# A change to a kernel

A Trainium2 kernel in Tile for eight cores. Each change is traced through the code before it is run; then its result is given, and at the end why.

## The inputs

From the reference program:

~~~python
D_MODEL = 2048
BATCH = 1
SEQ = 256
DEPTH = 1
CHUNK = 64
N_META = 16
CONV_WIDTH = D_MODEL // 2
CONV_GROUPS = 8
CONV_KERNEL = 31
HEAD_DIM = 128
N_DELTA_HEADS = (D_MODEL // 2) // HEAD_DIM
DELTA_WIDTH = N_DELTA_HEADS * HEAD_DIM
SHORT_CONV = 4
MIX_WIDTH = CONV_WIDTH + DELTA_WIDTH
N_GROUPS = 4
EXPERTS_PER_GROUP = 8
N_EXPERTS = N_GROUPS * EXPERTS_PER_GROUP
TOP_K = 2
D_EXPERT = 512
EPS = 1e-6
IN_COLS = 2 * CONV_WIDTH + 4 * DELTA_WIDTH + 2 * N_DELTA_HEADS
kernel_name = 'hybrid_conformer_deltanet_hmoe'
_drawn_inputs = setup_float32
def setup_float32(seed: int = 0) -> dict:
    key = jax.random.key(0)
    ks = jax.random.split(key, 24)
    f32 = jnp.float32
    def nrm(k, shape, scale):
        return jax.random.normal(k, shape, f32) * scale
    dt = jnp.exp(jax.random.uniform(ks[9], (DEPTH, N_DELTA_HEADS), f32, math.log(1e-3), math.log(1e-1)))
    return {
        'x': nrm(ks[0], (BATCH, SEQ, D_MODEL), 1.0),
        'meta': nrm(ks[1], (N_META, D_MODEL), 1.0),
        'attn_norm': 1.0 + nrm(ks[2], (DEPTH, D_MODEL), 0.02),
        'w_in': nrm(ks[3], (DEPTH, D_MODEL, IN_COLS), D_MODEL ** -0.5),
        'conv_dw_w': nrm(ks[4], (DEPTH, CONV_KERNEL, CONV_WIDTH), CONV_KERNEL ** -0.5),
        'conv_dw_b': nrm(ks[5], (DEPTH, CONV_WIDTH), 0.02),
        'conv_ln_g': 1.0 + nrm(ks[6], (DEPTH, CONV_WIDTH), 0.02),
        'conv_ln_b': nrm(ks[7], (DEPTH, CONV_WIDTH), 0.02),
        'short_conv_w': nrm(ks[8], (DEPTH, SHORT_CONV, 3 * DELTA_WIDTH), SHORT_CONV ** -0.5),
        'a_log': jnp.log(jax.random.uniform(ks[10], (DEPTH, N_DELTA_HEADS), f32, 1.0, 16.0)),
        'dt_bias': dt + jnp.log(-jnp.expm1(-dt)),
        'delta_norm_g': 1.0 + nrm(ks[11], (DEPTH, HEAD_DIM), 0.02),
        'w_out': nrm(ks[12], (DEPTH, MIX_WIDTH, D_MODEL), MIX_WIDTH ** -0.5),
        'ffn_norm': 1.0 + nrm(ks[13], (DEPTH, D_MODEL), 0.02),
        'w_group': nrm(ks[14], (DEPTH, D_MODEL, N_GROUPS), D_MODEL ** -0.5),
        'b_group': nrm(ks[15], (DEPTH, N_GROUPS), 0.01),
        'w_router': nrm(ks[16], (DEPTH, D_MODEL, N_EXPERTS), D_MODEL ** -0.5),
        'b_router': nrm(ks[17], (DEPTH, N_EXPERTS), 0.01),
        'w_gate': nrm(ks[18], (DEPTH, N_EXPERTS, D_MODEL, D_EXPERT), D_MODEL ** -0.5),
        'w_up': nrm(ks[19], (DEPTH, N_EXPERTS, D_MODEL, D_EXPERT), D_MODEL ** -0.5),
        'w_down': nrm(ks[20], (DEPTH, N_EXPERTS, D_EXPERT, D_MODEL), D_EXPERT ** -0.5),
        'final_norm': 1.0 + nrm(ks[21], (D_MODEL,), 0.02),
    }
def setup_float32(seed=0):
    import zlib
    import numpy as np
    out = dict(_drawn_inputs(seed))
    spreads = {}
    factors = {'attn_norm': 3.403,
     'conv_ln_g': 12.531,
     'conv_ln_b': 24.536,
     'delta_norm_g': 3.714,
     'ffn_norm': 2.875,
     'b_group': 177.141,
     'b_router': 5.294,
     'final_norm': 21.144,
     'conv_dw_b': 3.368}
    for name, (base, spread) in spreads.items():
        noise = np.random.default_rng([zlib.crc32(name.encode()), seed]).standard_normal(out[name].shape)
        drawn = base * np.exp(spread * noise) if base else spread * noise
        out[name] = jnp.asarray(drawn.astype(out[name].dtype))
    for name, factor in factors.items():
        out[name] = (out[name] * factor).astype(out[name].dtype)
    return out
def setup_inputs():
    return {k: jnp.asarray(v).astype(jnp.bfloat16) for k, v in setup_float32(0).items()}
~~~

## The kernel

This version passes the check below. Parts that the changes do not touch are left out, as marked.

~~~python
import numpy as np
import ml_dtypes
from concourse import mybir
import concourse.bass as bass
F32 = mybir.dt.float32
F16 = mybir.dt.float16
BF16 = mybir.dt.bfloat16
I32 = mybir.dt.int32
U32 = mybir.dt.uint32
ACT = mybir.ActivationFunctionType
ALU = mybir.AluOpType
AX = mybir.AxisListType
ALL8 = [list(range(8))]
S8 = ("core_a", "core_b", "hbm")
EPS = 1e-6
C = 128
NOSYNC = mybir.DependencyInfo(mybir.DependencyClass.NoSync, mybir.DependencyReason.DATA)
SYNC = mybir.DependencyInfo(mybir.DependencyClass.Sync, mybir.DependencyReason.DATA)
def input_shard_spec():
    return {
        "conv_dw_w": (None, None, S8),
        "conv_dw_b": (None, S8),
        "conv_ln_g": (None, S8),
        "conv_ln_b": (None, S8),
        "w_router": (None, S8, None),
        "w_group": (None, S8, None),
        "a_log": (None, S8),
        "dt_bias": (None, S8),
        "w_out": (None, None, S8),
    }
def kernel(tc, ins, outs):
# ... lines 32 to 36 left out
    pid_dve = nc.vector.partition_id()
    def bc(ap, shape):
        return ap.broadcast_to(shape)
    ptab = nc.inline_tensor((1.0 * np.arange(8)).astype(np.float32).reshape(8, 1), name="pidtab")
    cst = tc.alloc_tile_pool(name="cst", bufs=1)
    wpool = tc.alloc_tile_pool(name="wpool", bufs=7)
    late = tc.alloc_tile_pool(name="late", bufs=1)
    ptp = tc.alloc_tile_pool(name="ptp", bufs=2, space=bass.MemoryType.PSUM)
    pmm = tc.alloc_tile_pool(name="pmm", bufs=4, space=bass.MemoryType.PSUM)
    pbk = tc.alloc_tile_pool(name="pbk", bufs=2, space=bass.MemoryType.PSUM)
    mx = tc.alloc_tile_pool(name="mx", bufs=1)
    def ps(shape, dt=F32, name="mm"):
        return pmm.tile(shape, dt, tag="mm", name=name)
    def pst_(shape, dt=F32, name="tp"):
        return ptp.tile(shape, dt, tag="tp", name=name)
    def slot16(name):
        return wpool.tile([128, 8192], BF16, tag="ws", name=name)
# ... lines 54 to 66 left out
    R_AN, R_SC = 0, 16
    R_FN, R_CW, R_CB, R_LG, R_LB, R_NG, R_FS = 28, 44, 75, 76, 77, 78, 79
    NV = 81
    vecA = mx.tile([16, 128], BF16, name="vecA")
    vecS = mx.tile([12, 128], BF16, name="vecS")
    warm2 = mx.tile([128, 512], BF16, name="warm2")
    w2_ = v.memset(warm2[:], 0.0)
    vecB = mx.tile([53, 128], BF16, name="vecB")
# ... lines 75 to 81 left out
    wbd = mx.tile([128, 16, 16], BF16, name="wbd")
    with nc.allow_non_contiguous_dma(reason="gate columns"):
        sy.dma_start(out=wbd[:], in_=ins["w_in"][0, :, 6144:6160].rearrange("(j p) c -> p j c", p=128))
    adt = cst.tile([128, 2], BF16, name="adt")
    GA, GB, Q, K, V, Z = range(6)
    def load_seg(sg):
        sy.dma_start(out=win[sg],
                     in_=ins["w_in"][0, :, bass.ds(pid_sp * 128 + 1024 * sg, 128)].rearrange("(j p) c -> p j c", p=128))
# ... lines 90 to 103 left out
    pidf = cst.tile([128, 1], F32, name="pidf")
    sy.dma_start(out=pidf[:], in_=ptab[bass.ds(pid_sp, 1), 0].partition_broadcast(128))
    wo = late.tile([128, 16, 256], BF16, tag="b8a", name="wo")
# ... lines 107 to 109 left out
    xres = late.tile([128, 2, 256], BF16, name="xres")
    sy.dma_start(out=xres[:], in_=ins["x"][0, :, bass.ds(pid_sp * 256, 256)].rearrange("(b p) d -> p b d", p=128))
    wrb = late.tile([128, 2, 36], BF16, name="wrb")
    sy.dma_start(out=wrb[:, :, 0:4], in_=ins["w_group"][0].rearrange("(j p) c -> p j c", p=128))
    sy.dma_start(out=wrb[:, :, 4:36], in_=ins["w_router"][0].rearrange("(j p) c -> p j c", p=128))
    biasb = late.tile([128, 36], BF16, name="biasb")
# ... lines 116 to 118 left out
    def wload(out_, in_, after=None):
        d = sy.dma_start(out=out_, in_=in_)
        k = 3 if deep[0] else 2
        if len(chain) >= k:
            tc.add_manual_dep(d.ins, chain[-k], SYNC, reason="bounded prefetch")
        if chain:
            tc.add_manual_dep(d.ins, chain[-1], NOSYNC, reason="order")
        if after is not None:
            tc.add_manual_dep(d.ins, after, SYNC, reason="exchange first")
        chain.append(d.ins.name)
    def load_gu(name, e, after=[None] * 4):
        w = slot16(f"{name}{e}")[:].rearrange("p (j f) -> p j f", j=16)
        for h in range(4):
            wload(w[:, 4 * h:4 * h + 4, :],
                  ins[name][0, bass.ds(pid_sp + 8 * e, 1), 512 * h:512 * h + 512, :].rearrange("o (j p) f -> p (o j) f", p=128), after[h])
        return w
    def load_dn(n):
        w = slot16(f"wd{n}")[:].rearrange("p (e j f) -> p e j f", e=4, j=4)
        for e in range(4):
            wload(w[:, e], ins["w_down"][0, bass.ds(pid_sp + 8 * e, 1), :, 512 * n:512 * n + 512].rearrange("o (j p) f -> p (o j) f", p=128))
        return w
    WG, WU = [None] * 4, [None] * 4
    WG[0] = load_gu("w_gate", 0)
    WU[0] = load_gu("w_up", 0)
    WG[1] = load_gu("w_gate", 1)
    last_pe = [None]
    def inorder(r):
        if last_pe[0] is not None:
            tc.add_manual_dep(r.ins, last_pe[0], NOSYNC, reason="PE order")
        last_pe[0] = r.ins.name
        return r
    def mm(out_, lhsT, rhs, start=True, stop=True):
        return inorder(pe.matmul(out_, lhsT=lhsT, rhs=rhs, start=start, stop=stop))
    def tr(out_, in_, ident):
        return inorder(pe.transpose(out_, in_, ident))
    def psb(shape, dt=F32, name="bk"):
        return pbk.tile(shape, dt, tag="bk", name=name)
    onef = cst.tile([128, 128], F32, name="onef")
    g.memset(onef[:], 1.0)
    idf = cst.tile([128, 128], F32, name="idf")
    idb = cst.tile([128, 128], BF16, name="idb")
    id16 = cst.tile([128, 128], F16, name="id16")
    for t_ in (idb, idf, id16):
        g.affine_select(out=t_[:], in_=onef[:], pattern=[[-1, 128]], compare_op=ALU.is_equal, fill=0.0, base=0, channel_multiplier=1)
    upf = cst.tile([128, 128], F32, name="upf")
    g.affine_select(out=upf[:], in_=onef[:], pattern=[[1, 128]], compare_op=ALU.is_ge, fill=0.0, base=0, channel_multiplier=-1)
    zf = mx.tile([128, 128], F32, tag="zt", bufs=1, name="zf")
    g.memset(zf[:], 0.0)
    neg = mx.tile([128, 128], F32, name="neg")
    g.affine_select(out=neg[:], in_=zf[:], pattern=[[1, 128]], compare_op=ALU.is_ge, fill=-1e30, base=0, channel_multiplier=-1)
    pos = mx.tile([128, 128], F32, name="pos")
    g.affine_select(out=pos[:], in_=zf[:], pattern=[[-1, 128]], compare_op=ALU.is_ge, fill=1e30, base=-1, channel_multiplier=1)
    bd = {b: mx.tile([128, 128], F16, name=f"bd{b}") for b in (16, 32, 64)}
    sel_tmp = mx.tile([128, 128], F32, tag="zt", bufs=1, name="sel_tmp")
# ... lines 173 to 178 left out
    bdsu = mx.tile([128, 128], F32, name="bdsu")
# ... lines 180 to 182 left out
    DM = {}
    for b, hi, lo in ((32, bd[32], bd[16]), (64, bd[64], bd[32])):
        DM[b] = mx.tile([128, 128], F16, name=f"dm{b}")
        g.tensor_tensor(out=DM[b][:], in0=lo[:], in1=hi[:], op=ALU.subtract)
    DM[128] = mx.tile([128, 128], F16, name="dm128")
    g.tensor_scalar(out=DM[128][:], in0=bd[64][:], scalar1=-1.0, scalar2=None, op0=ALU.add)
    nbd16 = mx.tile([128, 128], F16, name="nbd16")
    g.tensor_scalar(out=nbd16[:], in0=bd[16][:], scalar1=-1.0, scalar2=None, op0=ALU.mult)
    onem = cst.tile([128, 128], F32, name="onem")
    v.memset(onem[:], 1.0 / 128.0)
    oneb = cst.tile([128, 128], BF16, name="oneb")
    v.memset(oneb[:], 1.0)
    epst = cst.tile([128, 3], F32, name="epst")
    for k_, e_ in enumerate((EPS, EPS * EPS * 128.0, 4 * EPS)):
        v.memset(epst[:, k_:k_ + 1], e_)
    mhalf = cst.tile([128, 3], F32, name="mhalf")
    v.memset(mhalf[:], -0.5)
    def rsq(dst, src, scale, eps, shape, nm, after=None):
        x = cst.tile(shape, F32, name=nm + "x")
        i_ = v.tensor_scalar(out=x[:], in0=src, scalar1=scale, scalar2=eps, op0=ALU.mult, op1=ALU.add)
        if after is not None:
            tc.add_manual_dep(i_.ins, after.ins.name, NOSYNC, reason="order")
        return g.tensor_tensor(out=dst, in0=x[:], in1=mhalf[:, 0:shape[1]], op=ALU.pow)
    def rsq_wide(dst, p, eps):
        k = [EPS, EPS * EPS * 128.0, 4 * EPS].index(eps)
        return s.activation(out=dst, in_=p, func=ACT.Abs_reciprocal_sqrt, bias=epst[:, k:k + 1])
# ... lines 209 to 211 left out
    NPE = 11
    T_PE = list(range(0, NPE))
    T_DV = list(range(NPE, 24))
    T_PO = list(range(24, 31))
    s.preload_act_table_set("natural_log_exp_and_others")
    ss = mx.tile([128, 3], F32, name="ss")
# ... lines 218 to 221 left out
    tc.add_manual_dep(r0_.ins, w2_.ins.name, NOSYNC, reason="order")
    r1_ = s.activation(out=junk[:, 1, :], in_=xt[:, 1, :], func=ACT.Square, accum_out=ss[:, 2:3])
    vc = cst.tile([128, NV], F32, name="vc")
# ... lines 225 to 237 left out
        for jj in range(nj):
# ... lines 239 to 244 left out
    for j in range(16):
        if j in (7, 9, 11, 13, 15):
            prev_ = r1_ if j == 7 else last_uh
            last_uh = s.activation(out=uh[:, j, :], in_=pts[j], func=ACT.Copy, scale=vc[:, j:j + 1])
            tc.add_manual_dep(last_uh.ins, prev_.ins.name, NOSYNC, reason="order")
        else:
            prev_ = last_uv
            last_uv = v.tensor_scalar(out=uh[:, j, :], in0=pts[j], scalar1=vc[:, j:j + 1], scalar2=None, op0=ALU.mult)
            tc.add_manual_dep(last_uv.ins, prev_.ins.name, NOSYNC, reason="order")
    pvS_ = s.activation(out=vc[:, 16:28], in_=pvS[:], func=ACT.Copy)
    tc.add_manual_dep(pvS_.ins, last_uh.ins.name, NOSYNC, reason="order")
    rc = mx.tile([128, 3], F32, name="rc")
    rc_ = rsq(rc[:], ss[:], 1.0 / 2048, EPS, [128, 3], "r1", last_uv)
    for k in (4, 5, 6, 7, 8, 9, 10, 11, 0, 1, 2, 3):
        d_ = g.tensor_scalar(out=dsc[:, k, :], in0=idb[:], scalar1=vc[:, R_SC + k:R_SC + k + 1], scalar2=None, op0=ALU.mult)
        tc.add_manual_dep(d_.ins, rc_.ins.name, NOSYNC, reason="order")
    dr = mx.tile([128, 272], F32, tag="w1", bufs=1, name="dr")
# ... lines 262 to 264 left out
    OFF = [0, 16, 144]
# ... lines 266 to 272 left out
    def inproj(sg, two, p):
        for j in range(16):
            yield lambda j=j: mm(p[:], win[sg][:, j, :], uh[:, j, :], start=(j == 0), stop=(j == 15 and not two))
    def inproj_lo(sg, p):
        for j in range(16):
            yield lambda j=j: mm(p[:], win[sg][:, j, :], ul[:, j, :], start=False, stop=(j == 15))
    def run(it):
        for f in it:
            f()
# ... lines 282 to 298 left out
    bg = mx.tile([128, 3, 16], F32, name="bg")
    v.tensor_tensor(out=bg[:], in0=pbd[:], in1=bc(rc[:].unsqueeze(2), [128, 3, 16]), op=ALU.mult)
    adf = mx.tile([128, 2], F32, name="adf")
    tc.add_manual_dep(v.tensor_copy(adf[:], adt[:]).ins, last_dr.ins.name, NOSYNC, reason="order")
    bdt = mx.tile([128, 2, 3], F32, name="bdt")
    v.tensor_copy(bdt[:, 1, :], bg[:, :, bass.ds(pid_dve + 8, 1)].rearrange("p b c -> p (b c)"))
    v.tensor_scalar(out=bdt[:, 0, :], in0=bg[:, :, bass.ds(pid_dve, 1)].rearrange("p b c -> p (b c)"), scalar1=-80.0, scalar2=None, op0=ALU.max)
    m16 = mx.tile([128, 1], F32, name="m16")
    g.tensor_copy(m16[:], bd[16][:, 0:1])
    nega = mx.tile([128, 1], F32, name="nega")
    tc.add_manual_dep(s.activation(out=nega[:], in_=adf[:, 0:1], func=ACT.Exp).ins, last_uh.ins.name, NOSYNC, reason="order")
    t1 = mx.tile([128, 3], F32, name="t1")
    s.activation(out=t1[:], in_=bdt[:, 1, :], func=ACT.Abs, bias=adf[:, 1:2])
    t2 = mx.tile([128, 3], F32, name="t2")
    s.activation(out=t2[:], in_=t1[:], func=ACT.Exp, scale=-1.0)
    beta = mx.tile([128, 3], F32, name="beta")
    s.activation(out=beta[:], in_=bdt[:, 0, :], func=ACT.Exp, scale=-1.0)
    t3 = mx.tile([128, 3], F32, name="t3")
    ln_ = s.activation(out=t3[:], in_=t2[:], func=ACT.Ln, bias=1.0)
    def preload(name, after):
        i_ = s.preload_act_table_set(name)
        tc.add_manual_dep(i_.ins, after.ins.name, NOSYNC, reason="order")
        return i_
    preload("exp_and_others", ln_)
    gl = mx.tile([128, 3], F32, name="gl")
# ... lines 324 to 330 left out
    def short_pp(p, qi):
        pp = mx.tile([128, 275], F16, name=f"pp{qi}")
        g.memset(pp[:, 0:3], 0.0)
        v.tensor_tensor(out=pp[:, 3:275], in0=p[:], in1=rB[:], op=ALU.mult)
        return pp
    def short_conv(c, pp, qi):
        for k in range(4):
            yield lambda k=k: mm(c[:], dsc[:, 4 * qi + k, :], pp[:, k:k + 272], start=(k == 0), stop=(k == 3))
    def short_silu(c, qi):
        if qi != 1:
            y = mx.tile([128, 272], F16, name=f"y{qi}")
            s.activation(out=y[:], in_=c[:], func=ACT.Silu)
            return y
        th = mx.tile([128, 272], F32, tag="th", bufs=2, name=f"th{qi}")
        s.activation(out=th[:], in_=c[:], func=ACT.Tanh, scale=0.5)
        y = mx.tile([128, 272], F16, name=f"y{qi}")
        v.scalar_tensor_tensor(out=y[:], in0=th[:], scalar=1.0, in1=c[:], op0=ALU.add, op1=ALU.mult)
        return y
    res = {}
    UL = [12, 13, 14, 15] + list(range(12))
    def ul_part(j0, j1):
        for j in UL[j0:j1]:
            u_ = v.scalar_tensor_tensor(out=ul[:, j, :], in0=pts[j], scalar=vc[:, j:j + 1], in1=uh[:, j, :], op0=ALU.mult, op1=ALU.subtract)
            tc.add_manual_dep(u_.ins, last_uv.ins.name, SYNC, reason="order")
    def bulk_gen():
# ... lines 356 to 360 left out
        bB = mx.tile([128, 272], F32, name="bB")
# ... lines 362 to 364 left out
        aB = mx.tile([128, 272], F32, tag="w1", bufs=1, name="aB")
# ... lines 366 to 369 left out
        yhi = mx.tile([128, 286], BF16, name="yhi")
        ylo = mx.tile([128, 286], BF16, name="ylo")
        s.activation(out=yhi[:], in_=y32[:], func=ACT.Copy)
        g.tensor_tensor(out=ylo[:], in0=y32[:], in1=yhi[:], op=ALU.subtract)
        cb2 = mx.tile([128, 1], F32, name="cb2")
        v.tensor_scalar(out=cb2[:], in0=vc[:, R_CB:R_CB + 1], scalar1=2.0, scalar2=None, op0=ALU.mult)
        accD = mx.tile([128, 256], F32, name="accD")
        accP = mx.tile([128, 256], F32, name="accP")
        for i, k in enumerate(T_PO):
# ... lines 379 to 381 left out
            else:
                tmpP = mx.tile([128, 256], F32, tag="tmpP", bufs=2, name=f"tmpP{k}")
# ... lines 384 to 402 left out
        cv = mx.tile([128, 256], F32, tag="g1", bufs=4, name="cv")
# ... lines 404 to 410 left out
        cvc = mx.tile([128, 256], F32, tag="g1", bufs=4, name="cvc")
        v.tensor_tensor(out=cvc[:], in0=cv[:], in1=pmu[:], op=ALU.subtract)
        cs = mx.tile([128, 256], F32, tag="g1", bufs=4, name="cs")
# ... lines 414 to 423 left out
        zr = mx.tile([128, 256], F32, name="zr")
        v.tensor_tensor(out=zr[:], in0=pZ_[:, 16:272], in1=rB[:, 16:272], op=ALU.mult)
        zg = mx.tile([128, 256], F32, name="zg")
        s.activation(out=zg[:], in_=zr[:], func=ACT.Silu)
        res.update(zg=zg, cvc=cvc, pvr=pvr)
    def dv_taps(a, b):
        for i in range(a, b):
            k = T_DV[i]
            w = vc[:, R_CW + k:R_CW + k + 1]
            if i == 0:
                v.tensor_scalar(out=res["accD"][:], in0=res["y32"][:, k:k + 256], scalar1=w, scalar2=res["cb2"][:], op0=ALU.mult, op1=ALU.add)
            else:
                v.scalar_tensor_tensor(out=res["accD"][:], in0=res["y32"][:, k:k + 256], scalar=w, in1=res["accD"][:], op0=ALU.mult, op1=ALU.add)
    bulk = bulk_gen()
    def fill(n):
        for _ in range(n):
            f = next(bulk, None)
            if f is None:
                return
            f()
    pgc = pst_([128, 3], name="pgc")
    mm(pgc[:], upf[:], gl[:])
    gc = mx.tile([128, 3], F32, name="gc")
# ... lines 447 to 456 left out
    sqk = mx.tile([128, 272], BF16, name="sqk")
# ... lines 458 to 468 left out
    df = mx.tile([128, 3, 128], F32, tag="ua", bufs=1, name="df")
    v.tensor_tensor(out=df[:], in0=pgb[:], in1=bc(gc[:].unsqueeze(2), [128, 3, 128]), op=ALU.subtract)
    decT = xD[:, 0:384].rearrange("p (b c) -> p b c", b=3)
    decS = mx.tile([128, 3, 128], F32, name="decS")
    v.tensor_tensor(out=decS[:], in0=df[:], in1=bc(pos[:].unsqueeze(1), [128, 3, 128]), op=ALU.max)
    exps = [s.activation(out=decS[:], in_=decS[:], func=ACT.Exp, scale=-1.0)]
    kss = mx.tile([128, 3], F32, name="kss")
    v.tensor_scalar(out=kss[:], in0=pss[:], scalar1=4 * EPS, scalar2=None, op0=ALU.add)
    kr = mx.tile([128, 3], F32, name="kr")
    g.tensor_tensor(out=kr[:], in0=kss[:], in1=mhalf[:], op=ALU.pow)
    br2 = mx.tile([128, 3], F32, name="br2")
# ... lines 480 to 484 left out
    exps.append(s.activation(out=decT[:], in_=decT[:], func=ACT.Exp))
    egB = xD[:, 384:768].rearrange("p (b c) -> p b c", b=3)
    exps.append(s.activation(out=egB[:], in_=pgb[:], func=ACT.Exp))
    egc = mx.tile([128, 3], F32, name="egc")
    exps.append(s.activation(out=egc[:], in_=gc[:], func=ACT.Exp))
    kdc = mx.tile([128, 3], F32, name="kdc")
    kdc_ = s.activation(out=kdc[:], in_=df[:, :, 127], func=ACT.Exp)
    ld_ = preload("silu_and_others", kdc_)
    for x_ in exps:
        tc.add_manual_dep(ld_.ins, x_.ins.name, NOSYNC, reason="order")
    bgc = mx.tile([128, 3], F32, name="bgc")
    g.tensor_tensor(out=bgc[:], in0=br2[:], in1=egc[:], op=ALU.mult)
    hbeta = mx.tile([128, 3], F32, name="hbeta")
    g.tensor_tensor(out=hbeta[:], in0=beta[:], in1=kr[:], op=ALU.mult)
    DSm = {}
    for b in (32, 64, 128):
        DSm[b] = mx.tile([128, 2, 128], F16, name=f"DSm{b}")
# ... lines 502 to 504 left out
    P = mx.tile([128, 3, 128], F16, tag="P", bufs=3, name="P0")
# ... lines 506 to 510 left out
    Qm = mx.tile([128, 3, 128], F16, tag="Q", bufs=3, name="Q0")
    v.tensor_copy(Qm[:], pQT[:])
    Gs = mx.tile([128, 2, 128], F16, name="Gs")
    for b in range(2):
        s.activation(out=Gs[:, b], in_=pG[:, 1 + b, :], func=ACT.Copy, scale=br2[:, 1 + b:2 + b])
    E = {}
    for b in (32, 64, 128):
        E[b] = mx.tile([128, 2, 128], F16, name=f"E{b}")
# ... lines 519 to 522 left out
    kbg = mx.tile([128, 3, 128], F16, name="kbg")
    kd = mx.tile([128, 2, 128], F16, name="kd")
# ... lines 525 to 531 left out
    X = mx.tile([128, 3, 128], F16, tag="X", bufs=2, name="X1")
    v.tensor_tensor(out=X[:], in0=P[:], in1=idB, op=ALU.add)
    Zt = mx.tile([128, 3, 128], F16, tag="Z", bufs=2, name="Z1")
    v.tensor_tensor(out=Zt[:], in0=Qm[:], in1=idB, op=ALU.add)
    def mmn(p, lhs, rhs, n):
        for b in range(n):
            mm(p[:, b, :], lhs[:, b, :], rhs[:, b, :])
    def acc2(name, base, lhs, rhs, n):
        p = ps([128, n, 128], name=name)
        for b in range(n):
            mm(p[:, b, :], id16[:], base[:, b, :], start=True, stop=False)
            mm(p[:, b, :], lhs[:, b, :], rhs[:, b, :], start=False, stop=True)
        return p
    def upd(name, base, lhs, rhs, n):
        p = ps([128, n, 128], name=name)
        for b in range(n):
            mm(p[:, b, :], id16[:], base[:, b, :], start=True, stop=False)
            mm(p[:, b, :], lhs[:, b, :], rhs[:, b, :], start=False, stop=True)
        return p
    def square(st, P, Qm):
        pP = ps([128, 3, 128], name=f"pP{st}")
        mmn(pP, Qm, P, 3)
        pQ = ps([128, 3, 128], name=f"pQ{st}")
        mmn(pQ, P, Qm, 3)
        P2 = mx.tile([128, 3, 128], F16, tag="P", bufs=3, name=f"P{st + 1}")
        s.activation(out=P2[:], in_=pP[:], func=ACT.Copy)
        Q2 = mx.tile([128, 3, 128], F16, tag="Q", bufs=3, name=f"Q{st + 1}")
        v.tensor_copy(Q2[:], pQ[:])
        return P2, Q2
    def update(st, X, Zt, P, Qm):
        pX = upd(f"pX{st}", X, Qm, X, 3)
        X2 = mx.tile([128, 3, 128], F16, tag="X", bufs=2, name=f"X{st + 2}")
        v.tensor_copy(X2[:], pX[:])
        pZ = upd(f"pZ{st}", Zt, P, Zt, 3)
        Z2 = mx.tile([128, 3, 128], F16, tag="Z", bufs=2, name=f"Z{st + 2}")
        s.activation(out=Z2[:], in_=pZ[:], func=ACT.Copy)
        return X2, Z2
# ... lines 569 to 571 left out
    X, Zt = update(0, X, Zt, Pa, Qa)
    fill(2)
    Pc, Qc = square(2, Pb, Qb)
    X, Zt = update(1, X, Zt, Pb, Qb)
    fill(2)
    X, Zt = update(2, X, Zt, Pc, Qc)
    fill(8)
    ZM = Zt
    vn = mx.tile([128, 3, 128], F16, name="vn")
    vb = mx.tile([128, 3, 128], F16, name="vb")
    S = [None] * 2
    def meta_state():
# ... lines 584 to 595 left out
        S[0] = mx.tile([128, 128], F16, name="S0")
        s.activation(out=S[0][:], in_=pS0[:], func=ACT.Copy)
    X = X[:, 1:3, :]
    Zt = Zt[:, 1:3, :]
    for i, b in enumerate((32, 64, 128)):
        pp_ = ps([128, 2, 128], name=f"pp{b}")
        mmn(pp_, E[b], Zt, 2)
        Pp = mx.tile([128, 2, 128], F16, tag="Pp", bufs=2, name=f"Pp{b}")
# ... lines 604 to 610 left out
        Zn = mx.tile([128, 2, 128], F16, tag="Zn", bufs=2, name=f"Zn{b}")
        v.tensor_copy(Zn[:], pz[:])
        if b != 128:
# ... lines 614 to 616 left out
            Xn = mx.tile([128, 2, 128], F16, tag="Xn", bufs=2, name=f"Xn{b}")
            s.activation(out=Xn[:], in_=px[:], func=ACT.Copy)
            X = Xn[:]
# ... lines 620 to 628 left out
    ZT = [ZM[:, 0, :], Zt[:, 0, :], Zt[:, 1, :]]
# ... lines 630 to 632 left out
    nwT = mx.tile([128, 2, 128], F16, name="nwT")
# ... lines 634 to 638 left out
    intraT = mx.tile([128, 2, 128], F16, name="intraT")
    v.tensor_tensor(out=intraT[:], in0=pqk[:], in1=decT[:, 1:3, :], op=ALU.mult)
    qdT = mx.tile([128, 2, 128], F16, name="qdT")
    g.tensor_tensor(out=qdT[:], in0=yq[:, 16:272].rearrange("p (b t) -> p b t", b=2), in1=egB[:, 1:3, :], op=ALU.mult)
    qsq = mx.tile([128, 256], BF16, name="qsq")
    s.activation(out=qsq[:], in_=yq[:, 16:272], func=ACT.Square, scale=float(np.sqrt(128.0 * EPS)))
    fill(3)
    for b in (1, 2):
# ... lines 647 to 651 left out
        if b == 1:
            pst1 = ps([128, 128], name="pS1")
            mm(pst1[:], kd[:, 1, :], vn[:, 1, :])
            S[1] = mx.tile([128, 128], F16, name="S1")
# ... lines 656 to 662 left out
    def conv_tail():
        cvc, pvr = res["cvc"], res["pvr"]
        cr = mx.tile([128, 256], F32, tag="g1", bufs=4, name="cr")
        rsq_wide(cr[:], pvr[:], 4 * EPS)
        v.tensor_tensor(out=cvc[:], in0=cvc[:], in1=cr[:], op=ALU.mult)
        m32 = mx.tile([128, 256], F32, tag="g1", bufs=4, name="m32")
        s.activation(out=m32[:], in_=cvc[:], func=ACT.Silu, scale=vc[:, R_LG:R_LG + 1], bias=vc[:, R_LB:R_LB + 1])
        v.tensor_copy(mixc[:, 0, :], m32[:])
        v.tensor_tensor(out=mixc[:, 1, :], in0=m32[:], in1=mixc[:, 0, :], op=ALU.subtract)
        return cc.remote_dma_broadcast_einops(ec[:], mixc[:], remote_sem=sem_c, repeat="R p c t -> S p R c t")
    mixd = late.tile([128, 256], F16, name="mixd")
    mixc = late.tile([128, 2, 256], BF16, name="mixc")
    ed = late.tile([128, 8, 256], F16, tag="b4", name="ed")
    ec = late.tile([128, 8, 2, 256], BF16, tag="b8b", name="ec")
    e2 = late.tile([128, 2, 8, 256], BF16, name="e2")
    el = late.tile([128, 8, 74], F32, name="el")
# ... lines 679 to 684 left out
    osq = mx.tile([128, 256], BF16, name="osq")
# ... lines 686 to 689 left out
    of = mx.tile([128, 256], F32, name="of")
    v.scalar_tensor_tensor(out=of[:], in0=pof, scalar=vc[:, R_NG:R_NG + 1], in1=zg[:], op0=ALU.mult, op1=ALU.mult)
    orr = mx.tile([128, 256], F32, name="orr")
    rsq_wide(orr[:], pms[:], EPS * EPS * 128.0)
    last_mix = v.tensor_tensor(out=mixd[:], in0=of[:], in1=orr[:], op=ALU.mult)
    nd = cc.remote_dma_broadcast_einops(ed[:], mixd[:], remote_sem=sem_d, repeat="R p t -> S p R t")
    for i_ in range(14):
# ... lines 697 to 703 left out
    pmm = tc.alloc_tile_pool(name="pm2", bufs=6, space=bass.MemoryType.PSUM)
    mo = tc.alloc_tile_pool(name="mo", bufs=1)
# ... lines 706 to 715 left out
    h2 = late.tile([128, 2, 256], F32, name="h2")
    for b in range(2):
        v.tensor_tensor(out=h2[:, b, :], in0=ph[b][:], in1=xres[:, b, :], op=ALU.add)
    wrf = late.tile([128, 2, 36], F32, name="wrf")
    for j in range(2):
        w_ = v.tensor_scalar(out=wrf[:, j, :], in0=wrb[:, j, :], scalar1=vc[:, R_FS + j:R_FS + j + 1], scalar2=None, op0=ALU.mult)
        tc.add_manual_dep(w_.ins, last_mix.ins.name, NOSYNC, reason="DVE order")
# ... lines 723 to 726 left out
    h2T = mo.tile([128, 2, 2, 128], F32, tag="jt", name="h2T")
    v.tensor_copy(h2T[:, 0], ph2[:, 0])
    s.activation(out=h2T[:, 1], in_=ph2[:, 1], func=ACT.Copy)
    lgp = late.tile([128, 2, 37], F32, name="lgp")
    jk = mo.tile([128, 2, 256], F32, name="jk")
# ... lines 732 to 739 left out
    h2b = late.tile([128, 2, 256], BF16, name="h2b")
    preload("abs_reciprocal_sqrt_and_small", s.activation(out=h2b[:], in_=h2[:], func=ACT.Copy))
    nh = cc.remote_dma_broadcast_einops(e2[:], h2b[:], remote_sem=sem_h, repeat="R p c t -> S p c R t")
    cc.wait_inc(sem_l, nl, acquire=[el[:]])
    cc.wait_inc(sem_h, nh, acquire=[e2[:]])
    col.__exit__(None, None, None)
    WU[1] = load_gu("w_up", 1)
    WG[2] = load_gu("w_gate", 2, [ph_first, None, None, None])
    lg = mo.tile([128, 2, 37], F32, name="lg")
    lg_ = v.tensor_reduce(out=lg[:].rearrange("p b c -> p (b c)"), in_=el[:].rearrange("p r c -> p c r"), axis=AX.X, op=ALU.add)
    after = lg_.ins.name
    WU[2] = load_gu("w_up", 2, [None, after, None, None])
    deep[0] = True
    WG[3] = load_gu("w_gate", 3)
    for i_ in range(10):
        wp = pst_([128, 512], name="wp3")
        w_ = mm(wp[:], oneb[:], wo[:, 0:2, :])
        if i_ == 0:
            tc.add_manual_dep(w_.ins, lg_.ins.name, SYNC, reason="order")
    r2 = mo.tile([128, 2], F32, name="r2")
    preload("exp_and_others", s.activation(out=r2[:], in_=lg[:, :, 36], func=ACT.Abs_reciprocal_sqrt, scale=1.0 / 2048, bias=epst[:, 0:1]))
    lo = mo.tile([128, 2, 36], F32, name="lo")
    for b in range(2):
        v.scalar_tensor_tensor(out=lo[:, b, :], in0=lg[:, b, 0:36], scalar=r2[:, b:b + 1], in1=biasb[:], op0=ALU.mult, op1=ALU.add)
    gm = mo.tile([128, 2], F32, name="gm")
    v.tensor_reduce(out=gm[:], in_=lo[:, :, 0:4], axis=AX.X, op=ALU.max)
    pen = mo.tile([128, 2, 4], F32, name="pen")
    for b in range(2):
        pen_ = v.tensor_scalar(out=pen[:, b], in0=lo[:, b, 0:4], scalar1=gm[:, b:b + 1], scalar2=-1e30, op0=ALU.is_lt, op1=ALU.mult)
    gd = mo.tile([128, 2, 4], F32, name="gd")
    gd_ = v.tensor_tensor(out=gd[:], in0=lo[:, :, 0:4], in1=bc(gm[:].unsqueeze(2), [128, 2, 4]), op=ALU.subtract)
    ge = mo.tile([128, 2, 4], F32, name="ge")
    s.activation(out=ge[:], in_=gd[:], func=ACT.Exp)
    le = mo.tile([128, 2, 4, 8], F32, name="le")
    tc.add_manual_dep(gd_.ins, pen_.ins.name, NOSYNC, reason="order")
    v.tensor_tensor(out=le[:], in0=lo[:, :, 4:36].rearrange("p b (g e) -> p b g e", g=4), in1=bc(pen[:].unsqueeze(3), [128, 2, 4, 8]), op=ALU.add)
    top = mo.tile([128, 2, 8], F32, name="top")
    idx = mo.tile([128, 2, 8], U32, name="idx")
# ... lines 778 to 780 left out
    iot4 = mo.tile([128, 4], F32, name="iot4")
    g.iota(iot4[:], pattern=[[8, 4]], base=0, channel_multiplier=0, allow_small_or_imprecise_dtypes=True)
    g.tensor_scalar(out=iot4[:], in0=iot4[:], scalar1=pidf[:], scalar2=None, op0=ALU.add)
    iotC = mo.tile([128, C], F32, name="iotC")
    g.iota(iotC[:], pattern=[[1, C]], base=1, channel_multiplier=0, allow_small_or_imprecise_dtypes=True)
    upb = mo.tile([128, 128], BF16, name="upb")
    g.tensor_copy(upb[:], upf[:])
    oh = mo.tile([128, 2, 2, 4], F32, name="oh")
    v.tensor_tensor(out=oh[:], in0=bc(idx[:, :, 0:2].unsqueeze(3), [128, 2, 2, 4]),
                    in1=bc(iot4[:].unsqueeze(1).unsqueeze(1), [128, 2, 2, 4]), op=ALU.is_equal)
    an = mo.tile([128, 2], BF16, name="an")
    with nc.allow_low_precision(reason="counts 0 and 1 are exact"):
        v.tensor_reduce(out=an[:], in_=oh[:].rearrange("p b k e -> p b (k e)"), axis=AX.X, op=ALU.add)
    anb = an
    pr = ps([128, 2], name="pr")
    pe.matmul(pr[:, 0:1], lhsT=upb[:], rhs=anb[:, 0:1], start=True, stop=True)
    pe.matmul(pr[:, 1:2], lhsT=oneb[:], rhs=anb[:, 0:1], start=True, stop=False)
    pe.matmul(pr[:, 1:2], lhsT=upb[:], rhs=anb[:, 1:2], start=False, stop=True)
    slot = mo.tile([128, 2], F32, name="slot")
    sl_ = v.tensor_tensor(out=slot[:], in0=pr[:], in1=an[:], op=ALU.mult)
    sel = mo.tile([128, 2, C], F16, name="sel")
    for b in range(2):
        se_ = v.tensor_scalar(out=sel[:, b], in0=iotC[:], scalar1=slot[:, b:b + 1], scalar2=r2[:, b:b + 1], op0=ALU.is_equal, op1=ALU.mult)
    pg = mo.tile([128, 2], F32, name="pg")
    tc.add_manual_dep(v.tensor_reduce(out=pg[:], in_=ge[:], axis=AX.X, op=ALU.add).ins, se_.ins.name, NOSYNC, reason="order")
    v.reciprocal(pg[:], pg[:])
    w12 = mo.tile([128, 2, 2], F32, name="w12")
    dv = mo.tile([128, 2], F32, name="dv")
    tc.add_manual_dep(v.tensor_tensor(out=dv[:], in0=top[:, :, 1], in1=top[:, :, 0], op=ALU.subtract).ins, se_.ins.name, NOSYNC, reason="order")
    ev = mo.tile([128, 2], F32, name="ev")
    preload("silu_and_others", s.activation(out=ev[:], in_=dv[:], func=ACT.Exp))
    v.tensor_scalar(out=dv[:], in0=ev[:], scalar1=1.0, scalar2=None, op0=ALU.add)
    v.reciprocal(dv[:], dv[:])
    v.tensor_tensor(out=w12[:, :, 0], in0=dv[:], in1=pg[:], op=ALU.mult)
    v.tensor_tensor(out=w12[:, :, 1], in0=w12[:, :, 0], in1=ev[:], op=ALU.mult)
    ow = mo.tile([128, 2, 2, 4], F32, name="ow")
    v.tensor_tensor(out=ow[:].rearrange("p b k e -> p (b k) e"), in0=oh[:].rearrange("p b k e -> p (b k) e"),
                    in1=bc(w12[:].rearrange("p b k -> p (b k)").unsqueeze(2), [128, 4, 4]), op=ALU.mult)
    wt = mo.tile([128, 2, 4], F16, name="wt")
    v.tensor_tensor(out=wt[:], in0=ow[:, :, 0, :], in1=ow[:, :, 1, :], op=ALU.add)
    sel01 = mo.tile([128, 2, C], F16, name="sel01")
    for b in range(2):
        v.tensor_scalar(out=sel01[:, b], in0=iotC[:], scalar1=slot[:, b:b + 1], scalar2=None, op0=ALU.is_equal)
    e2f = e2[:].rearrange("p b r t -> p b (r t)")
    ug = mo.tile([128, 16, C], F16, name="ug")
    for q in range(4):
        pgt = ps([128, 4, C], name=f"pgt{q}")
        for jj in range(4):
            j = 4 * q + jj
            for b in range(2):
                pe_last = pe.matmul(pgt[:, jj, :], lhsT=e2f[:, b, 128 * j:128 * j + 128], rhs=sel[:, b], start=(b == 0), stop=(b == 1))
        for jj in range(4):
            j = 4 * q + jj
            gcol = vc[:, R_FN + j:R_FN + j + 1]
            if j % 2:
                s.activation(out=ug[:, j, :], in_=pgt[:, jj, :], func=ACT.Copy, scale=gcol)
            else:
                v.tensor_scalar(out=ug[:, j, :], in0=pgt[:, jj, :], scalar1=gcol, scalar2=None, op0=ALU.mult)
    e2own = mo.tile([128, 4, 2, 64], BF16, name="e2own")
    v.tensor_copy(e2own[:].rearrange("p n b c -> p b n c"),
                  e2f.rearrange("p b (n c) -> p b n c", n=4)[:, :, :, bass.ds(pid_dve * 64, 64)])
    pm_ = ps([128, 4], name="pm_")
    for b in range(2):
        pe.matmul(pm_[:], lhsT=sel01[:, b], rhs=wt[:, b, :], start=(b == 0), stop=(b == 1))
    msl = mo.tile([128, 4], F32, name="msl")
    s.activation(out=msl[:], in_=pm_[:], func=ACT.Copy)
    selT = mo.tile([128, 2, 128], F16, name="selT")
    pst = ptp.tile([128, 2, 128], F16, tag="tp", name="pst")
    for b in range(2):
        pe.transpose(pst[:, b, :], sel01[:, b], id16[:])
    s.activation(out=selT[:], in_=pst[:], func=ACT.Copy)
    hidT = mo.tile([128, 4, 4, C], F16, name="hidT")
    rin = mo.tile([128, 4, 8, 2, 64], BF16, name="rin")
    fa = mo.tile([128, 4, 8, 66], F32, name="fa")
    col2 = tc.collective(replica_groups=ALL8, shared_outs=[rin[:], fa[:]], sems=8, stream="out")
    c2 = col2.__enter__()
    WD = []
    def turn(e, hid):
        pt_ = ptp.tile([128, 4, C], F16, tag="tp", name=f"pht{e}")
        for f in range(4):
            mm_ = pe.transpose(pt_[:, f, :], hid[:, 128 * f:128 * f + 128], id16[:])
        s.activation(out=hidT[:, e, 0:2], in_=pt_[:, 0:2], func=ACT.Copy)
        v.tensor_copy(hidT[:, e, 2:4], pt_[:, 2:4])
    hids = []
    for e in range(4):
        wg, wu = WG[e], WU[e]
        pgg = ps([128, 512], name=f"pgg{e}")
        for j in range(16):
            pe.matmul(pgg[:], lhsT=ug[:, j, :], rhs=wg[:, j, :], start=(j == 0), stop=(j == 15))
        if e == 0:
            WU[3] = load_gu("w_up", 3)
        te = mo.tile([128, 512], F32, tag="te", bufs=2, name=f"te{e}")
        te_ = s.activation(out=te[:], in_=pgg[:], func=ACT.Silu)
        if e == 3:
            preload("abs_reciprocal_sqrt_and_small", te_)
        if e:
            turn(e - 1, hids[e - 1])
        pu_ = ps([128, 512], name=f"puu{e}")
        for j in range(16):
            pe.matmul(pu_[:], lhsT=ug[:, j, :], rhs=wu[:, j, :], start=(j == 0), stop=(j == 15))
        if e < 2:
            WD.append(load_dn(len(WD)))
            if e == 1:
                WD.append(load_dn(len(WD)))
        elif e == 2:
            WD.append(load_dn(len(WD)))
        hid = mo.tile([128, 512], F16, tag="hid", bufs=2, name=f"hid{e}")
        v.scalar_tensor_tensor(out=hid[:], in0=pu_[:], scalar=msl[:, e:e + 1], in1=te[:], op0=ALU.mult, op1=ALU.mult)
        hids.append(hid)
    gown = mo.tile([128, 4, 64], BF16, name="gown")
    with nc.allow_non_contiguous_dma(reason="own columns"):
        for n in range(4):
            gl_ = sy.dma_start(out=gown[:, n, :], in_=ins["final_norm"][bass.ds(pid_sp * 64 + 512 * n, 64)].partition_broadcast(128))
            tc.add_manual_dep(gl_.ins, after, SYNC, reason="exchange first")
    fo = late.tile([128, 2, 4, 8, 64], BF16, tag="b8a", name="fo")
    sent = {}
    def rs_piece(n):
        c2.wait_inc(c2.sems[n], sent[n], acquire=[rin[:, n]])
        prr = ps([128, 128], name=f"prr{n}")
        for r in range(8):
            pe.matmul(prr[:], lhsT=idb[:], rhs=rin[:, n, r].rearrange("p b d -> p (b d)"), start=(r == 0), stop=False)
        pe.matmul(prr[:], lhsT=idb[:], rhs=e2own[:, n].rearrange("p b d -> p (b d)"), start=False, stop=True)
        h3f = mo.tile([128, 66], F32, tag="h3", bufs=2, name=f"h3{n}")
        h3 = h3f[:, 0:64].bitcast(BF16)
        pv = prr[:].rearrange("p (b d) -> p b d", b=2)
        hs = h3f[:, 64:66]
        v.tensor_tensor(out=h3.rearrange("p (b d) -> p b d", b=2), in0=pv, in1=bc(gown[:, n].unsqueeze(1), [128, 2, 64]), op=ALU.mult)
        for b in range(2):
            s.activation(out=jf[:, b], in_=pv[:, b], func=ACT.Square, accum_out=hs[:, b:b + 1])
        sent[4 + n] = c2.remote_dma_broadcast_einops(fa[:, n], h3f[:], remote_sem=c2.sems[4 + n], repeat="R p d -> S p R d")
    jf = mo.tile([128, 2, 64], F32, name="jf")
    for n in range(4):
        wd = WD[n]
        py = ps([128, 512], name=f"py{n}")
        for e in range(4):
            if n == 0 and e == 3:
                turn(3, hids[3])
            for f in range(4):
                pe.matmul(py[:], lhsT=hidT[:, e, f, :], rhs=wd[:, e, f, :], start=(e == 0 and f == 0), stop=(e == 3 and f == 3))
        y = mo.tile([128, 512], F16, tag="y", bufs=2, name=f"y{n}")
        s.activation(out=y[:], in_=py[:], func=ACT.Copy)
        acc = mo.tile([128, 2, 512], BF16, tag="acc", bufs=2, name=f"acc{n}")
        for b in range(2):
            pa = ps([128, 512], name=f"pa{b}{n}")
            pe.matmul(pa[:], lhsT=selT[:, b, :], rhs=y[:], start=True, stop=True)
            if b:
                s.activation(out=acc[:, b], in_=pa[:], func=ACT.Copy)
            else:
                v.tensor_copy(acc[:, b], pa[:])
        sent[n] = c2.remote_dma_broadcast_einops(rin[:, n], acc[:], remote_sem=c2.sems[n], rearrange="R p b (S d) -> S p R b d", sizes={"S": 8})
        if n >= 1:
            rs_piece(n - 1)
# ... lines 933 to 936 left out
    fsum = mo.tile([128, 2], F32, name="fsum")
    v.tensor_reduce(out=fsum[:], in_=fa[:, :, :, 64:66].rearrange("p n r b -> p b n r"), axis=AX.XY, op=ALU.add)
    rf = mo.tile([128, 2], F32, name="rf")
# ... lines 940 to 954 left out
~~~

## The check

Each version is built for the chip and then run in the instruction-level simulator with its race detector on. The run must end, and the outputs must be finite and agree with the reference within bounds. A version can fail by a data race, a semaphore race, a deadlock, NaN or inf, wrong values, a read of memory that it has not written, or a refusal by the build. The simulator fills memory that was never written with NaN and refuses most reads of bytes that still belong to an earlier tile. Tile gives a tile its slot at its first write; tiles of one tag take their slots in the order in which the code first writes them, while other ready work may be reordered; a deadlock over slots is found when the kernel is built.

## Change 1, to the kernel above

~~~diff
--- before.py
+++ after.py
@@ -14,6 +14,7 @@
 S8 = ("core_a", "core_b", "hbm")
 EPS = 1e-6
 C = 128
+W = 64
 NOSYNC = mybir.DependencyInfo(mybir.DependencyClass.NoSync, mybir.DependencyReason.DATA)
 SYNC = mybir.DependencyInfo(mybir.DependencyClass.Sync, mybir.DependencyReason.DATA)
 def input_shard_spec():
@@ -751,7 +752,7 @@
     WU[2] = load_gu("w_up", 2, [None, after, None, None])
     deep[0] = True
     WG[3] = load_gu("w_gate", 3)
-    for i_ in range(10):
+    for i_ in range(5):
         wp = pst_([128, 512], name="wp3")
         w_ = mm(wp[:], oneb[:], wo[:, 0:2, :])
         if i_ == 0:
@@ -788,19 +789,36 @@
     oh = mo.tile([128, 2, 2, 4], F32, name="oh")
     v.tensor_tensor(out=oh[:], in0=bc(idx[:, :, 0:2].unsqueeze(3), [128, 2, 2, 4]),
                     in1=bc(iot4[:].unsqueeze(1).unsqueeze(1), [128, 2, 2, 4]), op=ALU.is_equal)
-    an = mo.tile([128, 2], BF16, name="an")
-    with nc.allow_low_precision(reason="counts 0 and 1 are exact"):
-        v.tensor_reduce(out=an[:], in_=oh[:].rearrange("p b k e -> p b (k e)"), axis=AX.X, op=ALU.add)
-    anb = an
-    pr = ps([128, 2], name="pr")
-    pe.matmul(pr[:, 0:1], lhsT=upb[:], rhs=anb[:, 0:1], start=True, stop=True)
-    pe.matmul(pr[:, 1:2], lhsT=oneb[:], rhs=anb[:, 0:1], start=True, stop=False)
-    pe.matmul(pr[:, 1:2], lhsT=upb[:], rhs=anb[:, 1:2], start=False, stop=True)
+    mk = mo.tile([128, 2, 4], BF16, name="mk")
+    v.tensor_tensor(out=mk[:], in0=oh[:, :, 0], in1=oh[:, :, 1], op=ALU.add)
+    pr = ps([128, 2, 4], name="pr")
+    pc = ps([128, 2, 4], name="pc")
+    zb = mo.tile([128, 2, 4], BF16, name="zb")
+    g.memset(zb[:], 0.0)
+    mm(pr[:], upb[:], mk[:], start=True, stop=False)
+    mm(pr[:, 1, :], oneb[:], mk[:, 0, :], start=False, stop=False)
+    for e in range(3):
+        for b in range(2):
+            mm(pr[:, :, e + 1:4], oneb[:], bc(mk[:, b, e:e + 1].unsqueeze(1), [128, 2, 3 - e]), start=False, stop=(e == 2 and b == 1))
+    mm(pc[:], oneb[:], zb[:], start=True, stop=False)
+    for b in range(2):
+        mm(pc[:, 1, :], oneb[:], mk[:, b, :], start=False, stop=False)
+    for e in range(3):
+        for b in range(2):
+            mm(pc[:, 0, e + 1:4], oneb[:], bc(mk[:, b, e:e + 1], [128, 3 - e]), start=False, stop=(e == 2 and b == 1))
+    slot4 = mo.tile([128, 2, 4], F32, name="slot4")
+    v.tensor_tensor(out=slot4[:], in0=pr[:], in1=mk[:], op=ALU.mult)
     slot = mo.tile([128, 2], F32, name="slot")
-    sl_ = v.tensor_tensor(out=slot[:], in0=pr[:], in1=an[:], op=ALU.mult)
+    v.tensor_reduce(out=slot[:], in_=slot4[:], axis=AX.X, op=ALU.add)
     sel = mo.tile([128, 2, C], F16, name="sel")
     for b in range(2):
         se_ = v.tensor_scalar(out=sel[:, b], in0=iotC[:], scalar1=slot[:, b:b + 1], scalar2=r2[:, b:b + 1], op0=ALU.is_equal, op1=ALU.mult)
+    cnt = mo.tile([1, 2, 4], I32, name="cnt")
+    cn_ = v.tensor_scalar(out=cnt[:], in0=pc[0:1], scalar1=float(C), scalar2=None, op0=ALU.min)
+    tc.add_manual_dep(cn_.ins, se_.ins.name, NOSYNC, reason="order")
+    ET = mybir.EngineType
+    first = [nc.values_load(cnt[0:1, 0, e:e + 1], engines=[ET.DVE], min_val=0, max_val=C) for e in range(4)]
+    many = [nc.values_load(cnt[0:1, 1, e:e + 1], engines=[ET.DVE, ET.PE, ET.Activation], min_val=0, max_val=C) for e in range(4)]
     pg = mo.tile([128, 2], F32, name="pg")
     tc.add_manual_dep(v.tensor_reduce(out=pg[:], in_=ge[:], axis=AX.X, op=ALU.add).ins, se_.ins.name, NOSYNC, reason="order")
     v.reciprocal(pg[:], pg[:])
@@ -822,7 +840,13 @@
     for b in range(2):
         v.tensor_scalar(out=sel01[:, b], in0=iotC[:], scalar1=slot[:, b:b + 1], scalar2=None, op0=ALU.is_equal)
     e2f = e2[:].rearrange("p b r t -> p b (r t)")
-    ug = mo.tile([128, 16, C], F16, name="ug")
+    ug = mo.tile([128, 16, 2 * C], F16, name="ug")
+    zz_ = g.memset(ug[:, :, C:2 * C], 0.0)
+    wB = mo.tile([128, 4, 2 * C], F16, name="wB")
+    g.memset(wB[:, :, C:2 * C], 0.0)
+    hidT = mo.tile([128, 4, 4, 2 * C], F16, name="hidT")
+    hz_ = v.memset(hidT[:].rearrange("p e f c -> p (e f c)"), 0.0)
+    tc.add_manual_dep(hz_.ins, last_mix.ins.name, NOSYNC, reason="order")
     for q in range(4):
         pgt = ps([128, 4, C], name=f"pgt{q}")
         for jj in range(4):
@@ -833,60 +857,52 @@
             j = 4 * q + jj
             gcol = vc[:, R_FN + j:R_FN + j + 1]
             if j % 2:
-                s.activation(out=ug[:, j, :], in_=pgt[:, jj, :], func=ACT.Copy, scale=gcol)
+                s.activation(out=ug[:, j, 0:C], in_=pgt[:, jj, :], func=ACT.Copy, scale=gcol)
             else:
-                v.tensor_scalar(out=ug[:, j, :], in0=pgt[:, jj, :], scalar1=gcol, scalar2=None, op0=ALU.mult)
+                v.tensor_scalar(out=ug[:, j, 0:C], in0=pgt[:, jj, :], scalar1=gcol, scalar2=None, op0=ALU.mult)
     e2own = mo.tile([128, 4, 2, 64], BF16, name="e2own")
     v.tensor_copy(e2own[:].rearrange("p n b c -> p b n c"),
                   e2f.rearrange("p b (n c) -> p b n c", n=4)[:, :, :, bass.ds(pid_dve * 64, 64)])
-    pm_ = ps([128, 4], name="pm_")
-    for b in range(2):
-        pe.matmul(pm_[:], lhsT=sel01[:, b], rhs=wt[:, b, :], start=(b == 0), stop=(b == 1))
-    msl = mo.tile([128, 4], F32, name="msl")
-    s.activation(out=msl[:], in_=pm_[:], func=ACT.Copy)
+    pwb = ps([128, 4, C], name="pwb")
+    for e in range(4):
+        for b in range(2):
+            mm(pwb[:, e, :], bc(wt[:, b, e:e + 1], [128, 128]), sel01[:, b], start=(b == 0), stop=(b == 1))
+    s.activation(out=wB[:, :, 0:C], in_=pwb[:], func=ACT.Copy)
     selT = mo.tile([128, 2, 128], F16, name="selT")
     pst = ptp.tile([128, 2, 128], F16, tag="tp", name="pst")
     for b in range(2):
         pe.transpose(pst[:, b, :], sel01[:, b], id16[:])
     s.activation(out=selT[:], in_=pst[:], func=ACT.Copy)
-    hidT = mo.tile([128, 4, 4, C], F16, name="hidT")
-    rin = mo.tile([128, 4, 8, 2, 64], BF16, name="rin")
+    rin = late.tile([128, 4, 8, 2, 64], BF16, tag="b8b", name="rin")
     fa = mo.tile([128, 4, 8, 66], F32, name="fa")
     col2 = tc.collective(replica_groups=ALL8, shared_outs=[rin[:], fa[:]], sems=8, stream="out")
     c2 = col2.__enter__()
     WD = []
-    def turn(e, hid):
-        pt_ = ptp.tile([128, 4, C], F16, tag="tp", name=f"pht{e}")
-        for f in range(4):
-            mm_ = pe.transpose(pt_[:, f, :], hid[:, 128 * f:128 * f + 128], id16[:])
-        s.activation(out=hidT[:, e, 0:2], in_=pt_[:, 0:2], func=ACT.Copy)
-        v.tensor_copy(hidT[:, e, 2:4], pt_[:, 2:4])
-    hids = []
+    def window(e, k):
+        off = first[e] + W * k
+        uw = mo.tile([128, 16, W], F16, tag="uw", bufs=2, name=f"uw{e}{k}")
+        v.tensor_copy(uw[:], ug[:, :, bass.ds(off, W)])
+        pgu = [ps([128, 4, W], name=f"pg{q}{e}{k}") for q in range(2)]
+        for q, w in ((0, WG[e]), (1, WU[e])):
+            for f in range(4):
+                for j in range(16):
+                    pe.matmul(pgu[q][:, f, :], lhsT=w[:, j, 128 * f:128 * f + 128], rhs=uw[:, j, :], start=(j == 0), stop=(j == 15))
+        te = mo.tile([128, 4, W], F32, tag="te", bufs=2, name=f"te{e}{k}")
+        te_ = s.activation(out=te[:], in_=pgu[0][:], func=ACT.Silu)
+        v.tensor_tensor(out=te[:], in0=te[:], in1=bc(wB[:, e, bass.ds(off, W)].unsqueeze(1), [128, 4, W]), op=ALU.mult)
+        v.tensor_tensor(out=hidT[:, e, :, bass.ds(off, W)], in0=te[:], in1=pgu[1][:], op=ALU.mult)
+        return te_
     for e in range(4):
-        wg, wu = WG[e], WU[e]
-        pgg = ps([128, 512], name=f"pgg{e}")
-        for j in range(16):
-            pe.matmul(pgg[:], lhsT=ug[:, j, :], rhs=wg[:, j, :], start=(j == 0), stop=(j == 15))
+        te_ = window(e, 0)
+        with tc.If(many[e] > W):
+            window(e, 1)
         if e == 0:
             WU[3] = load_gu("w_up", 3)
-        te = mo.tile([128, 512], F32, tag="te", bufs=2, name=f"te{e}")
-        te_ = s.activation(out=te[:], in_=pgg[:], func=ACT.Silu)
-        if e == 3:
-            preload("abs_reciprocal_sqrt_and_small", te_)
-        if e:
-            turn(e - 1, hids[e - 1])
-        pu_ = ps([128, 512], name=f"puu{e}")
-        for j in range(16):
-            pe.matmul(pu_[:], lhsT=ug[:, j, :], rhs=wu[:, j, :], start=(j == 0), stop=(j == 15))
-        if e < 2:
+        if e < 3:
             WD.append(load_dn(len(WD)))
-            if e == 1:
-                WD.append(load_dn(len(WD)))
-        elif e == 2:
+        if e == 1:
             WD.append(load_dn(len(WD)))
-        hid = mo.tile([128, 512], F16, tag="hid", bufs=2, name=f"hid{e}")
-        v.scalar_tensor_tensor(out=hid[:], in0=pu_[:], scalar=msl[:, e:e + 1], in1=te[:], op0=ALU.mult, op1=ALU.mult)
-        hids.append(hid)
+    s.preload_act_table_set("abs_reciprocal_sqrt_and_small")
     gown = mo.tile([128, 4, 64], BF16, name="gown")
     with nc.allow_non_contiguous_dma(reason="own columns"):
         for n in range(4):
@@ -913,10 +929,8 @@
         wd = WD[n]
         py = ps([128, 512], name=f"py{n}")
         for e in range(4):
-            if n == 0 and e == 3:
-                turn(3, hids[3])
             for f in range(4):
-                pe.matmul(py[:], lhsT=hidT[:, e, f, :], rhs=wd[:, e, f, :], start=(e == 0 and f == 0), stop=(e == 3 and f == 3))
+                pe.matmul(py[:], lhsT=hidT[:, e, f, 0:C], rhs=wd[:, e, f, :], start=(e == 0 and f == 0), stop=(e == 3 and f == 3))
         y = mo.tile([128, 512], F16, tag="y", bufs=2, name=f"y{n}")
         s.activation(out=y[:], in_=py[:], func=ACT.Copy)
         acc = mo.tile([128, 2, 512], BF16, tag="acc", bufs=2, name=f"acc{n}")
~~~

### Trace

1. Hunks in order.
 - `W = 64` is a new constant.
 - The warm-up loop goes from 10 to 5 matmuls into tag `tp`.
 - `an` and the scalar rank give way to `mk`, `pr` [128,2,4], `pc` [128,2,4], `zb`, `slot4`; `cnt` and eight `values_load` registers are added.
 - `ug` widens to 2*C columns; `wB` is new; `hidT` moves up, widens and is zeroed.
 - `ug` writes are restricted to `0:C`.
 - `pm_`/`msl` become `pwb`/`wB`. `rin` moves from `mo` to `late`, tag `b8b`.
 - `turn` and `hid` go; `window(e, k)` and `tc.If(many[e] > W)` arrive. The last table preload loses its `after`.
 - The down projection reads `hidT[:, e, f, 0:C]`, without the interleaved `turn`.

2. Warm-up. `wp` is written and never read in either version. The `lg_` dependency sits on `i_ == 0`, which remains. Only PE activity changes.

3. Can a token have two of this core's experts, making `mk` 2 or merging two slots? `iot4` is 8*g + pid, one expert per group. `pen` puts -1e30 on all but the best group before `top`, so both choices lie in one group. At most one element of `mk[t, b, :]` is 1. Summing `slot4` over e therefore picks out one rank.

4. Rank arithmetic. `upf` is 1 where column >= partition, so `mm(pr[:], upb, mk, start=True)` gives inclusive ranks in each block, writing all 8 columns.
 `pr[:, 1, :]` then gains block 0's totals. For e=0, both b add expert 0's totals to columns 1:4 of both blocks; e=1 adds to 2:4; e=2 to 3:4 with stop at b=1.
 The broadcast shapes are [128,2,3], [128,2,2], [128,2,1], matching each output slice. With counts 10, 70, 5, 3, expert 1 ranks run from 11 to 80. Unselected tokens get slot 0, which `iotC` (base 1) never equals.

5. Do the partial `start=False` writes land on set bits? The Trainium skill's PSUM page says a matmul without `first_mm` adds where the bit is set. The opening write of `pr` covers every column; `pc` is opened by `mm(pc[:], oneb, zb, start=True)`, also every column. The two are separate tiles of tag `mm`, so neither start clears the other's bits. `zb` is written by `g.memset` before it is read.

6. `pc[:, 1, e]` totals both blocks; `pc[:, 0, e]` totals the experts before e. `cnt` is that, capped at 128, written as I32 from partition 0 of PSUM by VectorE: one PSUM input, SBUF output, integral values. In the example `first` = 0, 10, 80, 85 and `many` = 10, 70, 5, 3.

7. Register placement. `first` is loaded on DVE only. Every `bass.ds(off, W)` occurs in `v.tensor_copy(uw...)`, the `wB` multiply and the `hidT` write, all VectorE. `many` is loaded on DVE, PE and Activation, exactly the engines `window` uses. No Pool or SP instruction is inside the If.

8. Bounds. `off` is at most 128 + 64 = 192; plus 64 is 256, the width of `ug`, `wB` and `hidT`. The last legal window ends exactly at the edge.

9. Who writes those bytes? `ug[:, :, 0:C]` is written by even j on VectorE and odd j on ScalarE for all 16 j; `C:2*C` by `g.memset`. `wB[:, :, 0:C]` comes from `pwb`, the rest from a memset. `hidT` is fully zeroed by `hz_`, 4*4*256 elements, and later writes to it follow on the same tile. Every read column has a writer.

10. Does a window spill into another expert's columns wrongly? Expert 0 in the example computes slots 0..63 although only 0..9 are its own. `wB[:, 0, c]` is the sum over t of `wt[t,b,0]*sel01[t,b,c]`. For column 30, held by an expert-1 token, `wt[..., 0]` is 0, so the product is 0. It goes to `hidT[:, 0]`, separate from `hidT[:, 1]`. Expert 1 covers columns 10..73 with k=0; since 70 > 64, k=1 covers 74..137, and columns past 127 meet zeros. The two windows are disjoint, and 128 >= any capped count.

11. Layout. `lhsT=w[:, j, 128f:128f+128]` puts hidden index 128f+p on partition p, the layout `turn` produced by transposing. `wd[:, e, f, :]` has row 128f+p on p. The groups in `pgu[q]` finish all 16 j before the next f starts, so a bank-wide clear harms no open sum; 4*64*4 = 1024 bytes fit one bank. `pwb` is exactly 2048 bytes, with each e's pair closed before the next.

12. Operands. The stationary `bc(wt[:, b, e:e+1], [128,128])` has step 0 in F16, with moving `sel01` also F16. The column-step range for Fast Weight Load in the Trainium skill's TensorE page runs from -1,023 to 1,024 elements, so 0 is inside. The final multiply takes `te` from SBUF and `pgu[1]` from PSUM: one PSUM tensor.

13. Weight slots: seven. WG0, WU0, WG1, WU1, WG2, WU2, WG3 fill them. After e=0, WU3 takes WG0's and WD0 takes WU0's; after e=1, WD1 and WD2 take WG1's and WU1's; after e=2, WD3 takes WG2's. The donors' readers, including those in the If, all precede in code and need none of the incoming tiles. `window(3)` uses WU3, loaded after e=0. No cycle.

14. Other slots. An If body needs one `uw`, one `te` and two `mm`, against 2, 2 and 6; holders from k=0 depend on nothing inside the If. The inorder chain adds `pr`, `pc`, then `pwb`; `pwb` waits for slots freed by reading `pgt`, whose matmuls are not behind `pwb` in that chain.

15. `rin` in `ec`'s slot: can a peer write before this core has read `ec`? Both are 8192 bytes. Printed uses of `ec` end with the first exchange; its matmul readers are in omitted lines that feed `ph`, hence `h2`, `h2b` and this core's own contribution. `rin` is declared in `shared_outs` of `col2`, so its slot must be granted before peers send. `fo` reuses `wo`'s slot similarly but locally, which proves nothing about remote writes; the argument here rests on the declared `shared_outs`.

16. The unordered `preload_act_table_set`: could it precede a Silu and corrupt it? The ScalarE page says a back-end pass places a load before every activation needing one. An early move costs time.

17. Space in `mo`: +4096 (`ug`) +4096 (`hidT`) +2048 (`wB`) +4096 (`uw`) -8192 (`rin`) -2048 (`te`) -2048 (`hid`) is +2048, plus a few 32-byte tiles. Omitted allocations prevent a total.

18. Removed names `an`, `anb`, `msl`, `hids`, `turn`: no printed line uses them afterwards. `hidT`'s old declaration is removed, not duplicated.

19. Weighing. No fault follows from the printed lines. The riskiest new access is the runtime-offset window over `ug`/`hidT` under a condition that differs per core; it is closed by the 256-column width, the zeroing memsets and the `wB` mask. The residue is the builder's handling of the If inside an open collective, and 2 KiB of space. The forecast is a pass.

Verdict before the run: it passes the check (chance of passing: 75 in 100).

### Result

The version passed the check.

## Why change 1 passed

A near version read memory that it had not written, or went out of bounds:

~~~text
concourse.bass_interp.WorkerFailure: Worker process crashed during simulation: 1 (exit code 1), 2 (exit code 1), 3 (exit code 1), 4 (exit code 1), 5 (exit code 1), 6 (exit code 1), 7 (exit code 1), 8 (exit code 1)
Worker 1 raised RuntimeError: Attempt to read data for psum tensor pc_1220 (id: 102) accessed memory that's potentially conflicting with
- pms_1024 (line 50, id: 77)
(The other workers' errors are in this exception's `raised`, and on stderr.)
~~~

From that version to this one:

~~~diff
--- before.py
+++ after.py
@@ -794,12 +794,14 @@
     pr = ps([128, 2, 4], name="pr")
     pc = ps([128, 2, 4], name="pc")
-    mm(pr[:, 0, :], upb[:], mk[:, 0, :], start=True, stop=False)
-    mm(pr[:, 1, :], upb[:], mk[:, 1, :], start=False, stop=False)
+    zb = mo.tile([128, 2, 4], BF16, name="zb")
+    g.memset(zb[:], 0.0)
+    mm(pr[:], upb[:], mk[:], start=True, stop=False)
     mm(pr[:, 1, :], oneb[:], mk[:, 0, :], start=False, stop=False)
     for e in range(3):
         for b in range(2):
             mm(pr[:, :, e + 1:4], oneb[:], bc(mk[:, b, e:e + 1].unsqueeze(1), [128, 2, 3 - e]), start=False, stop=(e == 2 and b == 1))
-    for b in range(2):
-        mm(pc[:, 1, :], oneb[:], mk[:, b, :], start=(b == 0), stop=False)
+    mm(pc[:], oneb[:], zb[:], start=True, stop=False)
+    for b in range(2):
+        mm(pc[:, 1, :], oneb[:], mk[:, b, :], start=False, stop=False)
     for e in range(3):
         for b in range(2):
@@ -815,5 +817,4 @@
     cn_ = v.tensor_scalar(out=cnt[:], in0=pc[0:1], scalar1=float(C), scalar2=None, op0=ALU.min)
     tc.add_manual_dep(cn_.ins, se_.ins.name, NOSYNC, reason="order")
-    v.memset(cnt[:, 0, 0:1], 0)
     ET = mybir.EngineType
     first = [nc.values_load(cnt[0:1, 0, e:e + 1], engines=[ET.DVE], min_val=0, max_val=C) for e in range(4)]
~~~

The near version broke at the new `pc` tile. Column 0 of its prefix row, `pc[:, 0, 0]`, must be 0, yet the loops that add earlier experts write only `pc[:, 0, e + 1:4]`. The line that keeps it right is `mm(pc[:], oneb[:], zb[:], start=True, stop=False)`: with `zb` zeroed, it writes all eight columns and sets their bits, so every later `start=False` write adds to a known value and `cn_`, which reads all of `pc[0:1]`, meets only written columns.

The near version lacked it. Its first `pc` write was `mm(pc[:, 1, :], ..., start=(b == 0))`, and `pc[:, 0, 0]` was never written; the later `v.memset(cnt[:, 0, 0:1], 0)` repaired the result, not the read. The simulator refused: the read of `pc_1220` touched memory "potentially conflicting with" `pms_1024`, an earlier PSUM tile; `pc[:, 0, 0]` is the only column of `pc` that the near version read without writing. The deciding rule is the checker's, stated in the message and the check: it refuses most reads of bytes that still belong to an earlier tile. The same diff opens `pr` with one full-width matmul; its old pair already covered all columns, so that is not what the message names.

On a chip. No chip run of this version is shown, and a pass in the simulator leaves that open.

The trace in hindsight. The forecast was right. Step 5 decided it: `pc` "is opened by `mm(pc[:], oneb, zb, start=True)`, also every column". Step 6 read `pc[:, 0, e]` as the earlier experts' total, which for e=0 needs that zero write.

Step 14 is false where it has `pwb` wait for slots freed by reading `pgt`: by the printed lines `pr`, `pc` and the four `pgt` tiles fit the six `mm` slots, and `pr` is read for `slot4`, on which `sel` and so every `pgt` depends, so a slot is free for `pwb` without any read of `pgt`. Its conclusion stands.

Step 15 rested on left-out readers of `ec`, and step 14 on left-out PSUM use; the run settles the `rin` reuse, the If inside the open collective and the space total for the checker only. Step 19 named the window as riskiest, while the near run failed at `pc`.

To carry over. When a PSUM tile is filled by partial accumulating matmuls and then read whole, list the columns each matmul writes and check that together they cover every column read, even a column whose value is later overwritten.
